# A change to a kernel

A Trainium2 kernel in raw Bass. Each change is traced through the code before it is run; then its result is given, and at the end why.

## The inputs

From the reference program:

~~~python
D_MODEL = 1024
BATCH = 1
SEQ = 256
DEPTH = 1
CHUNK = 64
EPS = 1e-6
N_BRANCH = 2
CONV_DIM = D_MODEL
CONV_WIDTH = 3
SSM_EXPAND = 2
D_SSM = SSM_EXPAND * D_MODEL
SSM_HEAD_DIM = 64
SSM_HEADS = D_SSM // SSM_HEAD_DIM
SSM_GROUPS = 8
SSM_STATE = 128
SSM_CONV_WIDTH = 4
SSM_CONV_DIM = D_SSM + 2 * SSM_GROUPS * SSM_STATE
DT_MIN = 1e-3
DT_MAX = 1e-1
D_FF = 4 * D_MODEL
N_MOD = 6
HEAD_DIM = 64
FOX_HEADS = 8
DIFF_HEADS = 4
FOX_WIDTH = FOX_HEADS * HEAD_DIM
DIFF_WIDTH = DIFF_HEADS * 2 * HEAD_DIM
MIX_WIDTH = FOX_WIDTH + DIFF_WIDTH
IN_WIDTH = 3 * FOX_WIDTH + FOX_HEADS + 3 * DIFF_WIDTH
D_FF_2 = ((8 * D_MODEL // 3 + 255) // 256) * 256
BLOCK_Q = 128
_drawn_inputs = setup_inputs
def setup_inputs(seed=0):
    out = dict(first_inputs(seed))
    for name, value in second_inputs(seed + 1).items():
        if name != "x":
            out[name + "_2"] = value
    return out
def setup_inputs(seed=0):
    import zlib
    import numpy as np
    out = dict(_drawn_inputs(seed))
    spreads = {}
    factors = {'ssm_conv_b': 8.0,
     'd_skip': 7.037,
     'ssm_norm_w': 3.275,
     'ln1_g_2': 8.0,
     'ln2_g_2': 8.0,
     'b_f_2': 8.0,
     'fox_qk_g_2': 8.0,
     'diff_qk_g_2': 8.0,
     'diff_lam_2': 3.197,
     'diff_norm_g_2': 26.428}
    for name, (base, spread) in spreads.items():
        noise = np.random.default_rng([zlib.crc32(name.encode()), seed]).standard_normal(out[name].shape)
        drawn = base * np.exp(spread * noise) if base else spread * noise
        out[name] = __import__('jax').numpy.asarray(drawn.astype(out[name].dtype))
    for name, factor in factors.items():
        out[name] = (out[name] * factor).astype(out[name].dtype)
    return out
~~~

## The kernel

This version passes the check below. Parts that the changes do not touch are left out, as marked.

~~~python
from contextlib import ExitStack
import numpy as np
import concourse.bass as bass
from concourse import mybir
F32 = mybir.dt.float32
F32R = mybir.dt.float32r
I32 = mybir.dt.int32
ALU = mybir.AluOpType
ACT = mybir.ActivationFunctionType
AX_X = mybir.AxisListType.X
P = 128
T = 256
TT = T // P
# ... lines 14 to 16 left out
NB = CW // P
DSSM = 2 * D
HEADS = 32
GROUPS = 8
HD = 64
DFF1 = 4 * D
DFF2 = 2816
EPS = 1e-6
# ... lines 25 to 30 left out
U1, YC, YS, MG, U2, HID, U3, MX, U4, HID2 = 0, 8, 16, 32, 40, 48, 80, 88, 96, 104
class Step:
    def __init__(self, kind, j, part, kts, cols, act, kt0=0, k=0, nk=1):
        self.kind, self.j, self.part, self.kts, self.cols = kind, j, part, kts, cols
# ... lines 35 to 38 left out
        self.group = 1
# ... lines 40 to 42 left out
def plan():
    steps = []
    def add(kind, j, w, r0, rows, c0, cols, act, kt0=0, k=0, nk=1):
# ... lines 46 to 71 left out
    for j in range(DFF1 // CW):
        add("up", j, "w_up", 0, D, j * CW, CW, U2)
    for j in range(4):
# ... lines 75 to 83 stand in the diff
    for j in range(DFF2 // CW):
        add("gt", j, "w_gate_2", 0, D, j * CW, CW, U4)
# ... lines 86 to 90 left out
    for s in steps:
# ... lines 92 to 94 left out
        else:
# ... lines 96 to 102 stand in the diff
    turn = 0
    spare = {}
    for n, s in enumerate(steps):
# ... lines 106 to 109 left out
        for nb in range(NB):
            at = spare.get(n, [])
            if nb < len(at) and at[nb]:
                s.banks.append(at[nb])
            else:
                s.banks.append(f"acc{turn % NACC}")
                turn += 1
# ... lines 117 to 123 stand in the diff
        counts[s.full] += 1
    return steps
def tile_rows(w, part, kts):
    name, r0, rows, c0, cols = part
    return w[name][0][r0:r0 + rows, c0:c0 + cols].reshape(kts, P, cols).transpose(1, 0, 2).reshape(P, kts * cols)
N_VEC = 3 * HEADS + 8 + 4 * HD
def param_rows(w):
    rows = np.zeros((3, P, P), np.float32)
    at = 0
# ... lines 133 to 136 left out
    at = 0
# ... lines 138 to 151 left out
def build(nc, a, out):
    steps = plan()
# ... lines 154 to 161 left out
    X0, C0, Z0, I0 = (start_of[k] for k in ("xbc", "cc", "z", "dq"))
# ... lines 163 to 172 left out
        return col_step[c - NB * NA0 - 1] + 2
# ... lines 174 to 183 stand in the diff
        stream.append(("step", n))
        for m in col_at.get(n - 4, ()):
            stream.append(("col", m))
    with ExitStack() as ctx, ExitStack() as programs:
        def sb(name, shape, dt=F32, stack=ctx):
            return stack.enter_context(nc.sbuf_tensor(name, shape, dt))
# ... lines 190 to 195 left out
        S = Sems()
# ... lines 197 to 202 left out
        arena = ExitStack()
# ... lines 204 to 210 left out
        arena = ExitStack()
# ... lines 212 to 215 left out
        arena = ExitStack()
# ... lines 217 to 219 left out
        arena = ExitStack()
        qk = sb("qk", [P, 16, T], F32, arena)
# ... lines 222 to 227 stand in the diff
        arena.close()
        sb("arena", [P, 18, D])
# ... lines 230 to 235 left out
        small = sb("small", [P, 16])
        ident = sb("ident", [P, P])
        ones = sb("ones", [P, P])
        blk64 = sb("blk64", [P, P])
        tri = sb("tri", [P, T])
# ... lines 241 to 243 left out
        pick = sb("pick", [P, HEADS], F32R)
        mask_ts = sb("mask_ts", [P, 3 * P])
        dist_ts = sb("dist_ts", [P, 3 * P])
# ... lines 247 to 249 left out
        stg = sb("stg", [P, 2, T + 3])
        cv = sb("cv", [P, 2, T])
        cct = sb("cct", [P, 2, T])
# ... lines 253 to 261 stand in the diff
        maps = sb("maps", [P, 3 * 2 * 3 * P])
# ... lines 263 to 276 stand in the diff
        dta = sb("dta", [P, TT, 2 * HEADS])
        nac = sb("nac", [P, TT, HEADS])
        hb = par_all[:, 3 * P:3 * P + 3 * HEADS].rearrange("p (a b) -> p a b", b=HEADS)
        nega = sb("nega", [P, HEADS])
# ... lines 281 to 291 stand in the diff
        ssm_w = par[:, 2, :]
# ... lines 293 to 297 left out
        NEG_LAM = small[:, 0:1]
# ... lines 299 to 333 left out
        def square_used(k):
            for n, b0, b1 in ((0, 0, KB), (1, KB, 2 * KB), (2, 2 * KB, 4 * KB), (4, 4 * KB, 5 * KB)):
                if b0 <= k < b1:
# ... lines 337 to 340 left out
                        return "xsum_done", SUMS[n]
# ... lines 342 to 349 stand in the diff
            return range(NB * (zs - 5), NB * (zs - 4)) if 5 <= zs < 13 else ()
# ... lines 351 to 353 left out
        def wait_step(eng, n):
            if steps[n].last:
                eng.wait_ge(S("acc_ready"), steps[n].g + NB)
# ... lines 357 to 389 left out
        def _(pool):
# ... lines 391 to 433 left out
            def add_squares(n, b):
                for x in range(2 if n == 2 else 1):
# ... lines 436 to 444 left out
                    pool.tensor_tensor(rt[:, x, :], first, sq[:, k % 4, :], ALU.add).then_inc(S("sq_added"), 1)
            def lo_part(i):
# ... lines 447 to 475 stand in the diff
                    if 0 <= q < HEADS:
                        pool.wait_ge(S("exp_done"), q + 1)
                        pool.wait_ge(S("sc_done"), q // 4 + 1)
                        pool.tensor_tensor(EXS[q % 4], EXS[q % 4], sc[:, q // 4 % 2, :], ALU.mult).then_inc(S("mul_done"), 1)
# ... lines 480 to 499 left out
                if s.kind == "up":
                    for nb in range(NB):
                        lo_part(HID + NB * s.j + nb)
# ... lines 503 to 511 stand in the diff
                if s.kind == "u2":
# ... lines 513 to 515 left out
        def _(act):
# ... lines 517 to 523 left out
            def hi_part(i, shift=None):
                hi, _ = dest(i)
                x = fr[:, i % NF, :]
                act.wait_ge(S("f_ready"), i + 1)
                if shift is None:
                    act.activation(hi, x, ACT.Copy).then_inc(S("act_hi"), 1)
                else:
                    act.activation(hi, x, ACT.Identity, bias=shift)
                    act.activation(x, x, ACT.Identity, bias=shift).then_inc(S("act_hi"), 1)
# ... lines 533 to 549 left out
            def inverse_root(dst, sums, n, done):
                link(act.activation(dst, sums, ACT.Ln, bias=eps[:, 0:1], scale=1.0 / n))
                act.activation(dst, dst, ACT.Exp, scale=-0.5).then_inc(S(done), 1)
# ... lines 553 to 566 left out
            def link(ins):
                chain[0] += 1
                ins.then_inc(S("act_chain"), 1)
                act.wait_ge(S("act_chain"), chain[0])
# ... lines 571 to 585 left out
            act.activation(nega[:, :], hb[:, 1, :], ACT.Exp).then_inc(S("nega"), 1)
            act.wait_ge(S("lam_dots"), 1)
            act.activation(small[:, 4:6], small[:, 2:4], ACT.Exp).then_inc(S("lam_exp"), 1)
            split_hi(0)
            for b in range(KB):
                if b == 1:
                    split_hi(1)
# ... lines 593 to 629 stand in the diff
                s = steps[n]
                if 3 <= n + 2 < NS and not split_late(n):
# ... lines 632 to 651 left out
                for nb in range(NB):
# ... lines 653 to 695 left out
                    if s.kind in ("dq", "dk", "fq", "fk"):
# ... lines 697 to 700 left out
                        act.activation(qk[:, b, :], ps, ACT.Copy).then_inc(free, 1)
                    if s.kind in ("fv", "dv"):
                        o = (4 * (s.kind == "dv")) * P + s.j * CW
                        act.activation(v[:, nb, o:o + CW], ps, ACT.Copy).then_inc(free, 1)
                    prev = steps[n - 1].kind if n else ""
                    if nb == 0 and prev in ("dq", "dk", "fq", "fk"):
# ... lines 707 to 716 stand in the diff
                        dst = xs[:, fb, :] if fb < 16 else bct[:, fb - 16, :]
                        act.wait_ge(S("conv_done"), i + 1)
                        act.activation(dst, cv[:, i % 2, :], ACT.Silu).then_inc(S("silu_done"), 1)
# ... lines 720 to 728 left out
                    if 0 <= q < HEADS:
# ... lines 730 to 742 left out
                        bank = (M1, M2)[q % 2]
# ... lines 744 to 753 stand in the diff
                if n == SOFT_AT:
                    log1p_exp_parts(dtr[:, 1:6, :], dtr[:, 0, :], 0)
# ... lines 756 to 761 left out
# ... lines 762 to 769 stand in the diff
        def _(pe):
            free = {}
            def take(bank):
                if bank in free:
                    pe.wait_ge(S(free[bank][0]), free[bank][1])
# ... lines 775 to 807 left out
            def product_part(n, nb, i):
                s = steps[n]
                H, L = operands(s.act)
# ... lines 811 to 894 left out
            def z_spread(g):
                take("M4")
                pe.wait_ge(S("zroot"), g // 4 + 1)
                for t in range(TT):
# ... lines 899 to 963 stand in the diff
                for nb in range(NB):
# ... lines 965 to 980 left out
                    slot = NB * (n - X0) + nb
# ... lines 982 to 985 left out
# ... lines 986 to 1022 stand in the diff
                        take("M3")
# ... lines 1024 to 1034 left out
                if s.kind == "dn" and s.j == 3 and s.last:
# ... lines 1036 to 1043 stand in the diff
        @block.vector
        def _(dve):
            chain = [0]
            def link(ins):
                chain[0] += 1
                ins.then_inc(S("dve_chain"), 1)
                dve.wait_ge(S("dve_chain"), chain[0])
# ... lines 1051 to 1055 left out
            def f_slot(i):
                if i >= NF:
                    dve.wait_ge(S("act_lo"), i - NF + 1)
                return fr[:, i % NF, :]
            def make_gain(n):
                link(dve.scalar_tensor_tensor(gain[:, n, :], SCL[n], 1.0, LN[n], ALU.add, ALU.mult))
            def x_norm(n):
                dve.wait_ge(S("xroot"), ROOT[n])
                m = 3 if n == 2 else n
                for b in range(KB):
                    i = NORM_U[m] + b
                    f = f_slot(i)
                    ins = dve.scalar_tensor_tensor(f, xT[:, b, :], gain[:, m, b:b + 1], M3[:, 0:T], ALU.mult, ALU.mult)
# ... lines 1069 to 1137 left out
            def yadd_slot(q):
                if q >= 3 and q % 2:
                    p = (q - 3) // 2
# ... lines 1141 to 1186 stand in the diff
            jq = 0
            for n in range(NS):
# ... lines 1189 to 1200 left out
                for nb in range(NB):
# ... lines 1202 to 1211 left out
                    if s.kind == "xbc":
# ... lines 1213 to 1215 left out
                        for tap in (2, 1, 0):
                            o = 3 - tap
                            ins = dve.scalar_tensor_tensor(cv[:, i % 2, o:T], ps[:, 0:T - o],
# ... lines 1219 to 1251 left out
                        dve.tensor_tensor(f, ps, cv[:, nb, :], ALU.mult).then_inc(S("f_ready"), 1)
# ... lines 1253 to 1273 left out
                        dve.tensor_tensor(f_slot(i), ps, gt[:, nb, :], ALU.mult).then_inc(S("f_ready"), 1)
                    if s.kind == "u2":
# ... lines 1276 to 1278 left out
                        dve.tensor_tensor(f_slot(i), ps, gt[:, nb, :], ALU.mult).then_inc(S("f_ready"), 1)
                    q = NB * (n - SCAN0) + nb
                    if 0 <= q < HEADS + 2:
# ... lines 1282 to 1309 stand in the diff
                        dve.wait_ge(S("cum_hi"), 1)
                        dve.tensor_scalar(nac[:, :, :].rearrange("p a b -> p (a b)"), M3[:, 0:TT * HEADS], -1.0, None,
                                          ALU.mult).then_inc(S("nac_done"), 1)
                        low = cum_t[HEADS:2 * HEADS, 0:T]
                        link(dve.tensor_tensor(low, M3[HEADS:2 * HEADS, T:2 * T], low.bitcast(F32), ALU.subtract))
                        dve.tensor_copy(cum_t[0:2 * HEADS, T:3 * P], cum_t[0:2 * HEADS, P:T].bitcast(F32)).then_inc(S("cum_done"), 1)
                if n == SOFT_AT:
# ... lines 1317 to 1319 left out
                    for t in range(TT):
                        ins = dve.tensor_tensor(dta[:, t, :].rearrange("p (a h) -> p a h", h=HEADS),
                                                dt_sb[:, t, :].unsqueeze(1).to_broadcast([P, 2, HEADS]),
                                                nega[:, :].unsqueeze(1).to_broadcast([P, 2, HEADS]), ALU.mult)
# ... lines 1324 to 1331 stand in the diff
                    dve.wait_ge(S("zbc_done"), g + 1)
                    dve.scalar_tensor_tensor(f_slot(YS + b), xs[:, b, :], norm_w[:, b:b + 1], M4[:, 0:T], ALU.mult,
                                             ALU.mult).then_inc(S("f_ready"), 1)
# ... lines 1335 to 1344 left out
                if s.kind == "dn" and s.j == 3 and s.last:
                    dve.wait_ge(S("col_sum"), 64 - NB * NA0)
                    make_gain(3)
                    link(dve.tensor_tensor(gain[:, 3, :], gain[:, 3, :], final_w, ALU.mult))
# ... lines 1349 to 1356 stand in the diff
                    x_norm(4)
def kernel(**inputs):
# ... lines 1359 to 1364 left out
    steps = plan()
# ... lines 1366 to 1386 left out
~~~

## The check

Each version is built for the chip and then run in the instruction-level simulator with its race detector on. The run must end, and the outputs must be finite and agree with the reference within bounds. A version can fail by a data race, a semaphore race, a deadlock, NaN or inf, wrong values, a read of memory that it has not written, or a refusal by the build. The simulator fills memory that was never written with NaN and refuses most reads of bytes that still belong to an earlier tile. The race detector takes semaphore waits and drains, with what follows from them, as order. Queue order serves between TensorE's matmuls and transposes, except in the row-tile case below; on another engine it does not order a compute instruction's write after an earlier compute instruction's read, whatever the distance. It also counts as data races, when nothing orders them, two engines on one PSUM bank and 32-partition quadrant, reads included; two matmuls from different row tiles of one tiling mode into one bank and quadrant; and two Pool instructions in which different Q7 cores both read or both write the same 16 partitions, the cores being counted from each operand's start partition. A wait on an engine's compute instruction covers its earlier compute instructions. Most reads of SBUF or PSUM bytes last written under another tensor's name are refused, padding included.

## Change 1, to the kernel above

~~~diff
--- before.py
+++ after.py
@@ -75,9 +75,9 @@
         for k in range(4):
             add("dn", j, "w_down", k * D, D, j * CW, CW, HID, k * KB, k, 4)
     w2 = "w_in_2"
-    for kind, j, c0 in (("dq", 0, 1544), ("dk", 0, 2056), ("dv", 0, 2568), ("fg", 0, 1536),
-                        ("dq", 1, 1800), ("dk", 1, 2312), ("dv", 1, 2824),
-                        ("fq", 0, 0), ("fk", 0, 512), ("fq", 1, 256), ("fk", 1, 768), ("fv", 0, 1024), ("fv", 1, 1280)):
+    for kind, j, c0 in (("dq", 0, 1544), ("dk", 0, 2056), ("fg", 0, 1536), ("dq", 1, 1800), ("dk", 1, 2312),
+                        ("fq", 0, 0), ("fk", 0, 512), ("fq", 1, 256), ("fk", 1, 768),
+                        ("dv", 0, 2568), ("dv", 1, 2824), ("fv", 0, 1024), ("fv", 1, 1280)):
         add(kind, j, w2, 0, D, c0, 8 if kind == "fg" else CW, U3)
     for j in range(4):
         add("o2", j, "w_out_2", 0, D, j * CW, CW, MX)
@@ -96,7 +96,7 @@
             s.g = prev.g
         prev = s
     for n, s in enumerate(steps):
-        if s.kind in ("dt", "up", "dq", "gt") and s.j == 0:
+        if s.kind in ("dt", "up", "dq", "o2", "gt") and s.j == 0:
             s.group = 3 if s.kind == "dt" else 2
             for m in range(1, s.group):
                 steps[n + m].group = 0
@@ -117,7 +117,7 @@
         if s.group == 3:
             spare[n + 1], spare[n + 2] = [None, "M0"], ["M1", "M2"]
         if s.group == 2:
-            spare[n + 1] = [None, "M2" if s.kind == "dq" else "M0"]
+            spare[n + 1] = [None, {"dq": "M2", "o2": "M3"}.get(s.kind, "M0")]
     counts = {True: 0, False: 0}
     for s in steps:
         s.tile = counts[s.full]
@@ -174,10 +174,12 @@
     MOD1_AT = col_ready(40)
     assert MOD1_AT <= U0 and col_ready(64) <= start_of["dq"] and col_ready(88) <= start_of["gt"]
     MOD2_AT = W0
-    tick_at = {(I0 + slot // NB, slot % NB): m
-               for m, slot in enumerate((6, 7, 9, 10, 14, 15, 16, 18, 20, 21, 22, 23, 24, 25))}
+    S_AT = {6: 0, 8: 1, 12: 2, 14: 3, 16: 4, 18: 5, 20: 6, 22: 7}
+    T_AT = {9: 0, 11: 1, 15: 2, 17: 3, 19: 4, 20: 5, 21: 6, 22: 7, 23: 8, 24: 9, 25: 10, 26: 11}
+    PV_AT = {20: (0,), 21: (1,), 22: (2,), 23: (3,), 25: (4, 5), 26: (6, 7), 27: (8, 9), 28: (10, 11)}
+    FG = start_of["fg"]
     LO_NB = 1
-    last_ticks = range(len(tick_at), 21)
+    last_slots = range(NB * 13, NB * 13 + 3)
     stream = [("ada", 0), ("ada", 1), ("ada", 2), ("step", 0), ("step", 1), ("ada", 3), ("ada", 4), ("step", 2)]\
         + [("ada", n) for n in range(5, NA0)]
     for n in range(3, NS):
@@ -222,6 +224,9 @@
         v = sb("v", [P, TT, D], F32, arena)
         mxh = sb("mxh", [P, KB, T], F32R, arena)
         mxl = sb("mxl", [P, KB, T], F32R, arena)
+        pt = sb("pt", [P, 12, 3 * P], F32, arena)
+        od = sb("od", [P, 4, T], F32, arena)
+        fcum_t = sb("fcum_t", [P, 3 * P], F32R, arena)
         arena.close()
         arena = ExitStack()
         ada_w = sb("ada_w", [P, NA0, NB, D], F32, arena)
@@ -253,9 +258,7 @@
         gt = sb("gt", [P, 2, T])
         sq = sb("sq", [P, 4, T])
         rt = sb("rt", [P, 2, T])
-        diag_a = sb("diag_a", [P, 2, 2 * P])
-        diag_b = stg[:, :, :].rearrange("p a b -> p (a b)")[:, 0:4 * P].rearrange("p (a b) -> p a b", b=2 * P)
-        DIAG = [diag_a[:, 0, :], diag_a[:, 1, :], diag_b[:, 0, :], diag_b[:, 1, :]]
+        exb = sb("exb", [P, 3 * P])
         arena = ExitStack()
         cum_t = sb("cum_t", [P, 3 * P], F32R, arena)
         arena.close()
@@ -263,14 +266,13 @@
         seg, ex, sc = (maps[:, i * 6 * P:(i + 1) * 6 * P].rearrange("p (a b) -> p a b", b=3 * P) for i in range(3))
         colw = sb("colw", [P, 2, D])
         nmx = sb("nmx", [P, 2, 2])
-        qs = sb("qs", [P, 8])
-        qr = sb("qr", [P, 8])
-        qt = sb("qt", [P, 8])
+        qr = rt[:, :, :].rearrange("p a b -> p (a b)")
+        qt = sc[:, :, :].rearrange("p a b -> p (a b)")[:, 0:2 * T]
         zr = sb("zr", [P, GROUPS, TT])
         rs = sb("rs", [P, 4, 2])
         rr = sb("rr", [P, 4, 2])
         EX = [ex[:, 0, :], ex[:, 1, :]] + [t_[:, :, :].rearrange("p a b -> p (a b)")[:, 0:3 * P] for t_ in (gt, cct)]
-        EXS = [ex[:, 0, :], ex[:, 1, :]] + [t_[:, :, :].rearrange("p a b -> p (a b)")[:, 0:3 * P] for t_ in (diag_a, rt)]
+        EXS = [ex[:, 0, :], ex[:, 1, :], exb[:, :], qr[:, 0:3 * P]]
         dtr = cct[:, :, :].rearrange("p a b -> p (a b)")[:, 0:6 * TT * HEADS]\
             .rearrange("p (a b) -> p a b", b=TT * HEADS)
         dt_sb = sb("dt_sb", [P, TT, HEADS])
@@ -281,11 +283,11 @@
         dsk = sb("dsk", [P, HEADS // 2])
         bf = par_all[:, 3 * P + 3 * HEADS:3 * P + 3 * HEADS + 8]
         lamw = par_all[:, 3 * P + 3 * HEADS + 8:3 * P + N_VEC].rearrange("p (a b) -> p a b", b=HD)
-        nlf = sb("nlf", [P, TT, 8])
         fcum = sb("fcum", [P, TT, 8])
         acc = [ctx.enter_context(nc.psum_tensor(f"acc{i}", [P, 512], F32)) for i in range(NACC)]
         M0, M1, M2, M3, M4 = (ctx.enter_context(nc.psum_tensor(f"m{i}", [P, 512], F32)) for i in range(5))
-        BANK = {f"acc{i}": b for i, b in enumerate(acc)} | {"M0": M0, "M1": M1, "M2": M2}
+        BANK = {f"acc{i}": b for i, b in enumerate(acc)} | {"M0": M0, "M1": M1, "M2": M2, "M3": M3, "M4": M4}
+        PV_BANK = ["M4"] * 4 + ["M4", "M1", "M2", "M0"]
         ln_cols, ada_b = par[:, 0, 0:16], par[:, 0, 16:112]
         conv_w, norm_w, final_w = par[:, 1, 0:24], par[:, 1, 24:40], par[:, 1, 40:48]
         ln2_cols, ssm_b, qk_gain, dn_gain = par[:, 1, 48:64], par[:, 1, 64:96], par[:, 1, 96:100], par[:, 1, 100:101]
@@ -342,8 +344,10 @@
                     return "sq_added", added_at(n, max(b, 1), x) + 1
         def product_with(w):
             return w // 2 if w < 8 else w - 4
-        def product_of(w):
-            return product_with(w) if 0 <= w < 16 and (w >= 8 or w % 2) else None
+        def weights_of(c):
+            return EX[(2 * c + 1) % 4] if c < 4 else EX[c % 4]
+        def pv_bank(c):
+            return PV_BANK[c if c < 4 else 4 + (c - 4) // 2]
         def split_late(n):
             return I0 <= n < start_of["o2"]
         def z_blocks(zs):
@@ -447,29 +451,20 @@
                 hi, lo = dest(i)
                 pool.wait_ge(S("act_hi"), i + 1)
                 pool.tensor_tensor(lo, fr[:, i % NF, :], hi.bitcast(F32), ALU.subtract).then_inc(S("act_lo"), 1)
-            def attn_tick(m):
-                w = m - 1
-                if w < 16:
-                    pool.wait_ge(S("rr_ready"), w + 1)
-                    if w >= 4:
-                        pool.wait_ge(S("tr_done"), product_with(w - 4) + 1)
-                    for t in range(TT):
-                        ins = pool.tensor_scalar(DIAG[w % 4][:, t * P:(t + 1) * P], ident[:, :], rr[:, w % 4, t:t + 1],
-                                                 None, ALU.mult)
-                    ins.then_inc(S("diag_done"), 1)
-                c = product_of(m - 5)
-                if c is not None and c >= 4 and c % 2:
-                    lo_part(MX + 4 + (c - 4) // 2)
-                c = product_of(m - 6)
-                if c is not None and c < 4:
-                    lo_part(MX + c)
+            def attn_slot(at):
+                for c in PV_AT.get(at - 2, ()):
+                    if c < 4:
+                        lo_part(MX + c)
+                for c in PV_AT.get(at, ()):
+                    if c >= 4 and c % 2:
+                        lo_part(MX + 4 + (c - 4) // 2)
             for i in range(U1, YC):
                 lo_part(i)
             for n in range(NS):
                 s = steps[n]
                 for nb in range(NB):
-                    if (n, nb) in tick_at and tick_at[n, nb]:
-                        attn_tick(tick_at[n, nb])
+                    if split_late(n):
+                        attn_slot(NB * (n - I0) + nb)
                     if s.kind == "cb":
                         lo_part(YC + NB * s.j + nb)
                     q = NB * (n - SCAN0) + nb
@@ -503,9 +498,13 @@
                 if s.kind == "dq" and s.j == 0:
                     for i in range(U3, MX):
                         lo_part(i)
+                if n == FG:
+                    pool.wait_ge(S("nlf_done"), 1)
+                    pool.tensor_copy(fcum_t[2 * HEADS:P, :], ident[2 * HEADS:P, 0:1].to_broadcast([P - 2 * HEADS, 3 * P]))\
+                        .then_inc(S("fcum_zero"), 1)
                 if s.kind == "fv" and s.j == 1:
-                    for m in last_ticks:
-                        attn_tick(m)
+                    for at in last_slots:
+                        attn_slot(at)
                 if s.kind == "gt" and s.j == 0:
                     for i in range(U4, HID2):
                         lo_part(i)
@@ -593,37 +592,45 @@
                 if b == 3:
                     split_hi(2)
                 hi_part(U1 + b, SH[0][:, b:b + 1])
-            def attn_tick(m):
-                if m < 16:
-                    b, e = m % 2, EX[m % 4]
-                    act.wait_ge(S("mx_done"), m + 1)
-                    if m >= 4:
-                        act.wait_ge(S("tr_done"), product_with(m - 4) + 1)
-                    act.activation(e[:, 0:P], seg[:, b, 0:P], ACT.Exp, bias=nmx[:, b, 0:1],
-                                   accum_out=rs[:, m % 4, 0:1])
-                    act.activation(e[:, P:3 * P], seg[:, b, P:3 * P], ACT.Exp, bias=nmx[:, b, 1:2],
-                                   accum_out=rs[:, m % 4, 1:2]).then_inc(S("ex_done"), 1)
-                c = product_of(m - 2)
-                if c is not None:
+            def attn_slot(at):
+                if at in T_AT:
+                    c = T_AT[at]
                     act.wait_ge(S("tr_done"), c + 1)
-                    if c >= 2:
-                        act.wait_ge(S("pv_done"), c - 1)
-                    act.activation(sc[:, c % 2, :], M3[:, 0:3 * P], ACT.Copy).then_inc(S("pt_done"), 1)
-                c = product_of(m - 4)
-                if c is not None and c < 4:
-                    act.wait_ge(S("o_copied"), c + 1)
-                    act.activation(sq[:, 0, :], cv[:, c % 2, :], ACT.Square).then_inc(S("osq"), 1)
-                c = product_of(m - 5)
-                if c is not None and c < 4:
-                    act.wait_ge(S("osum"), c + 1)
-                    if c:
-                        act.wait_ge(S("f_ready"), MX + c)
-                    inverse_root(sq[:, 1, :], M0[:, 0:T], P, "oroot")
-                if c is not None and c >= 4 and c % 2:
-                    hi_part(MX + 4 + (c - 4) // 2)
-                c = product_of(m - 6)
-                if c is not None and c < 4:
-                    hi_part(MX + c)
+                    act.activation(pt[:, c, :], M3[:, 0:3 * P], ACT.Copy).then_inc(S("pt_done"), 1)
+                if at - 1 in S_AT:
+                    p = S_AT[at - 1]
+                    for w in (2 * p, 2 * p + 1) if p >= 4 else (2 * p,):
+                        act.wait_ge(S("rr_ready"), w + 1)
+                        e, r = EX[w % 4], rr[:, w % 4, :]
+                        act.activation(e[:, 0:P], e[:, 0:P], ACT.Identity, scale=r[:, 0:1])
+                        act.activation(e[:, P:3 * P], e[:, P:3 * P], ACT.Identity, scale=r[:, 1:2])\
+                           .then_inc(S("p_even" if p < 4 else "p_fox"), 1)
+                if at in S_AT:
+                    for w in (2 * S_AT[at], 2 * S_AT[at] + 1):
+                        b, e = w % 2, EX[w % 4]
+                        act.wait_ge(S("mx_done"), w + 1)
+                        if w >= 4:
+                            act.wait_ge(S("tr_done"), product_with(w - 4) + 1)
+                        act.activation(e[:, 0:P], seg[:, b, 0:P], ACT.Exp, bias=nmx[:, b, 0:1],
+                                       accum_out=rs[:, w % 4, 0:1])
+                        act.activation(e[:, P:3 * P], seg[:, b, P:3 * P], ACT.Exp, bias=nmx[:, b, 1:2],
+                                       accum_out=rs[:, w % 4, 1:2]).then_inc(S("ex_done"), 1)
+                for c in PV_AT.get(at - 1, ()):
+                    if c < 4:
+                        act.wait_ge(S("osum"), c + 1)
+                        if c:
+                            act.wait_ge(S("f_ready"), MX + c)
+                        inverse_root(sq[:, 1, :], M0[:, 0:T], P, "oroot")
+                for c in PV_AT.get(at, ()):
+                    if c < 4:
+                        act.wait_ge(S("o_copied"), c + 1)
+                        act.activation(sq[:, 0, :], od[:, c, :], ACT.Square).then_inc(S("osq"), 1)
+                for c in PV_AT.get(at - 2, ()):
+                    if c < 4:
+                        hi_part(MX + c)
+                for c in PV_AT.get(at, ()):
+                    if c >= 4 and c % 2:
+                        hi_part(MX + 4 + (c - 4) // 2)
             jq = 0
             pending = []
             for n in range(NS):
@@ -707,10 +714,8 @@
                         jq += 1
                         act.wait_ge(S("qsum_done"), jq)
                         if jq > 1:
-                            act.wait_ge(S("qbc_done"), jq - 1)
-                        act.activation(qs[:, :], M0[:, 0:8], ACT.Copy).then_inc(S("qsum_read"), 1)
-                        act.wait_ge(S("qsum_read"), jq)
-                        inverse_root(qr[:, :], qs[:, :], HD, "qroot")
+                            act.wait_ge(S("qk_done"), NB * (jq - 1))
+                        inverse_root(qr, M0[:, :], HD, "qroot")
                     if X0 <= n and NB * (n - X0) + nb - 1 in range(32):
                         i = NB * (n - X0) + nb - 1
                         fb = (i + 16) % 32
@@ -744,10 +749,14 @@
                         act.activation(EXS[q % 4][:, 0:T], bank[:, 0:T], ACT.Exp, bias=nac[:, 0, q:q + 1])
                         act.activation(EXS[q % 4][:, T:T + P], bank[:, T:T + P], ACT.Exp, bias=nac[:, 1, q:q + 1])\
                            .then_inc(S("exp_done"), 1)
-                    if (n, nb) in tick_at:
-                        attn_tick(tick_at[n, nb])
+                    if split_late(n):
+                        attn_slot(NB * (n - I0) + nb)
                     if split_late(n) and nb == 0:
                         split_hi(n + 2)
+                    if n == FG + 1 and nb == 1:
+                        act.wait_ge(S("fc_done"), 1)
+                        act.activation(fcum_t[0:2 * HEADS, P:3 * P], M0[0:2 * HEADS, T:2 * T], ACT.Copy)\
+                           .then_inc(S("fcum_hi"), 1)
                     if n == SOFT_AT + 2 and nb == 0:
                         act.wait_ge(S("ac_done"), 1)
                         act.activation(cum_t[0:2 * HEADS, 0:T], M3[0:2 * HEADS, T:2 * T], ACT.Copy).then_inc(S("cum_hi"), 1)
@@ -762,8 +771,8 @@
                 if s.kind == "dn" and s.j == 3 and s.last:
                     x_norm(2)
                 if s.kind == "fv" and s.j == 1:
-                    for m in last_ticks:
-                        attn_tick(m)
+                    for at in last_slots:
+                        attn_slot(at)
                 if s.kind == "o2" and s.j == 3:
                     x_norm(4)
         @block.tensor
@@ -899,65 +908,58 @@
                     ins = pe.matmul(M4[:, t * P:(t + 1) * P], zr[:, g, t:t + 1].to_broadcast([P, P]), ident[:, :], start=True, stop=True)
                 ins.then_inc(S("zbc_done"), 1)
                 free["M4"] = ("f_ready", YS + NB * (g + 1))
-            def attn_tick(m):
-                if m < 16:
-                    bank = (M1, M2)[m % 2]
-                    if m >= 2:
-                        pe.wait_ge(S("l_done"), m - 1)
-                    if m % 4 == 0:
-                        pe.wait_ge(S("qk_done"), m + 4)
-                    if m < 8:
-                        qb, kb, o = m // 2, 4 + m // 2, HD * (m % 2)
+            def attn_slot(at):
+                if at in S_AT:
+                    p = S_AT[at]
+                    pe.wait_ge(S("qk_done"), 4 * (p // 2 + 1))
+                    if p:
+                        pe.wait_ge(S("l_done"), 2 * p)
+                    fox = p >= 4
+                    q, k = (qk[:, 8 + p - 4, :], qk[:, 12 + p - 4, :]) if fox else (qk[:, p, :], qk[:, 4 + p, :])
+                    if fox:
+                        pe.wait_ge(S("fcum_done"), 2)
+                        pe.wait_ge(S("fcum_zero"), 1)
+                        for r, bank in enumerate((M1, M2)):
+                            f = 2 * (p - 4) + r
+                            pe.matmul(bank[:, 0:3 * P], pick[:, f:f + 1].to_broadcast([P, P]), fcum_t[:, :], start=True,
+                                      stop=False)
+                    for r, bank in ((0, M1), (HD, M2)):
+                        pe.matmul(bank[:, 0:P], q[r:r + HD, 0:P], k[r:r + HD, 0:P], start=not fox, stop=not fox)
+                    for r, bank in ((0, M1), (HD, M2)):
+                        pe.matmul(bank[:, P:3 * P], q[r:r + HD, P:T], k[r:r + HD, :], start=not fox, stop=True)\
+                          .then_inc(S("s_done"), 1)
+                if at in T_AT:
+                    c = T_AT[at]
+                    if c < 4:
+                        pe.wait_ge(S("p_diff"), c + 1)
                     else:
-                        qb, kb, o = 8 + (m - 8) // 2, 12 + (m - 8) // 2, HD * (m % 2)
-                    q, k = qk[o:o + HD, qb, :], qk[o:o + HD, kb, :]
-                    fox = m >= 8
-                    pe.matmul(bank[:, 0:P], q[:, 0:P], k[:, 0:P], start=True, stop=not fox)
-                    if fox:
-                        nl = [nlf[:, t, m - 8:m - 7].to_broadcast([P, P]) for t in range(TT)]
-                        pe.wait_ge(S("nlf_done"), 1)
-                        pe.matmul(bank[:, 0:P], nl[0], tri[:, 0:P], start=False, stop=True)
-                    ins = pe.matmul(bank[:, P:3 * P], q[:, P:T], k, start=True, stop=not fox)
-                    if fox:
-                        pe.matmul(bank[:, P:3 * P], nl[0], tri[:, :], start=False, stop=False)
-                        ins = pe.matmul(bank[:, 2 * P:3 * P], nl[1], tri[:, 0:P], start=False, stop=True)
-                    ins.then_inc(S("s_done"), 1)
-                c = product_of(m - 2)
-                if c is not None:
-                    w = m - 2
-                    pe.wait_ge(S("diag_done"), w + 1)
+                        pe.wait_ge(S("p_fox"), c - 3)
                     take("M3")
-                    pair = (w - 1, w) if c < 4 else (w,)
-                    for i, t in enumerate((0, 1, 1)):
-                        for w_ in pair:
-                            ins = pe.matmul(M3[:, i * P:(i + 1) * P], EX[w_ % 4][:, i * P:(i + 1) * P],
-                                            DIAG[w_ % 4][:, t * P:(t + 1) * P], start=(w_ == pair[0]), stop=(w_ == w))
+                    for i in range(3):
+                        ins = pe.transpose(M3[:, i * P:(i + 1) * P], weights_of(c)[:, i * P:(i + 1) * P], ident[:, :])
                     ins.then_inc(S("tr_done"), 1)
                     free["M3"] = ("pt_done", c + 1)
-                c = product_of(m - 3)
-                if c is not None:
-                    pe.wait_ge(S("pt_done"), c + 1)
-                    pt = sc[:, c % 2, :]
+                group = PV_AT.get(at, ())
+                if group:
+                    name = pv_bank(group[0])
+                    take(name)
+                    pe.wait_ge(S("pt_done"), group[-1] + 1)
+                    c = group[0]
                     pe.wait_ge(S("v_out"), NB * (c // 2 + 1 if c < 4 else 2 + c // 4))
+                    for t, (o, n_) in enumerate(((0, T), (P, P))):
+                        for c in group:
+                            lo_, m, r = (512 + c * P, P, 0) if c < 4 else ((c - 4) * HD, HD, HD * (c % 2))
+                            ins = pe.matmul(BANK[name][r:r + m, o:T], v[:, t, lo_:lo_ + m], pt[:, c, t * T:t * T + n_],
+                                            start=(t == 0), stop=(t == 1))
+                            if t:
+                                ins.then_inc(S("pv_done"), 1)
+                    free[name] = ("o_copied", c + 1) if c < 4 else ("f_ready", MX + 4 + (c - 4) // 2 + 1)
+                for c in PV_AT.get(at - 1, ()):
                     if c < 4:
-                        lo_, n_, o = 512 + c * P, P, 0
-                    else:
-                        lo_, n_, o = (c - 4) * HD, HD, HD * (c % 2)
-                    if c < 4 or c % 2 == 0:
-                        take("M4")
-                    pe.matmul(M4[o:o + n_, 0:T], v[:, 0, lo_:lo_ + n_], pt[:, 0:T], start=True, stop=False)
-                    pe.matmul(M4[o:o + n_, P:T], v[:, 1, lo_:lo_ + n_], pt[:, T:T + P], start=False, stop=True)\
-                      .then_inc(S("pv_done"), 1)
-                    if c < 4:
-                        free["M4"] = ("o_copied", c + 1)
-                    elif c % 2:
-                        free["M4"] = ("f_ready", MX + 4 + (c - 4) // 2 + 1)
-                c = product_of(m - 5)
-                if c is not None and c < 4:
-                    pe.wait_ge(S("osq"), c + 1)
-                    take("M0")
-                    pe.matmul(M0[:, 0:T], ones[:, :], sq[:, 0, :], start=True, stop=True).then_inc(S("osum"), 1)
-                    free["M0"] = ("oroot", c + 1)
+                        pe.wait_ge(S("osq"), c + 1)
+                        take("M0")
+                        pe.matmul(M0[:, 0:T], ones[:, :], sq[:, 0, :], start=True, stop=True).then_inc(S("osum"), 1)
+                        free["M0"] = ("oroot", c + 1)
             jq = 0
             for n in range(NS):
                 s = steps[n]
@@ -986,37 +988,24 @@
                     if nb == 0 and n and steps[n - 1].kind in ("dq", "dk", "fq", "fk"):
                         take("M0")
                         pe.wait_ge(S("qsq"), NB * (jq + 1))
-                        for i in range(NB):
-                            for t in range(TT):
-                                c = 4 * i + 2 * t
-                                ins = pe.matmul(M0[:, c:c + 2], sq[:, 2 + i, t * P:(t + 1) * P], blk64[:, 0:P:HD],
-                                                start=True, stop=True)
                         jq += 1
-                        ins.then_inc(S("qsum_done"), 1)
+                        pe.matmul(M0[:, :], blk64[:, :], sq[:, 2:4, :].rearrange("p a b -> p (a b)"), start=True, stop=True)\
+                          .then_inc(S("qsum_done"), 1)
                         free["M0"] = ("qsum_read", jq)
-                    if nb == 1 and n and steps[n - 1].kind in ("dq", "dk", "fq", "fk"):
-                        pe.wait_ge(S("qr_ready"), jq)
-                        take("M0")
-                        for i in range(NB):
-                            for t in range(TT):
-                                c = 4 * i + 2 * t
-                                ins = pe.matmul(M0[:, i * T + t * P:i * T + (t + 1) * P],
-                                                rt[:, :, :].rearrange("p a b -> p (a b)")[:, c * HD:(c + 2) * HD], ident[:, :],
-                                                start=True, stop=True)
-                        ins.then_inc(S("qbc_done"), 1)
-                        free["M0"] = ("qk_done", NB * jq)
-                    if (n, nb) in tick_at:
-                        attn_tick(tick_at[n, nb])
-                    if s.kind == "fq" and s.j == 0 and nb == 1:
+                    if split_late(n):
+                        attn_slot(NB * (n - I0) + nb)
+                    if n == FG + 1 and nb == 1:
                         pe.wait_ge(S("nlf_done"), 1)
                         take("M0")
                         for t in range(TT):
                             o = M0[:, t * 8:(t + 1) * 8]
                             if t:
-                                pe.matmul(o, ones[:, :], nlf[:, 0, :], start=True, stop=False)
-                            ins = pe.matmul(o, tri[:, 0:P], nlf[:, t, :], start=(t == 0), stop=True)
-                        ins.then_inc(S("fc_done"), 1)
-                        free["M0"] = ("fcum_done", 1)
+                                pe.matmul(o, ones[:, :], dta[:, 0, 0:8], start=True, stop=False)
+                            pe.matmul(o, tri[:, 0:P], dta[:, t, 0:8], start=(t == 0), stop=True)
+                        pe.matmul(M0[0:2 * HEADS, T:2 * T], dta[:, 0, :], tri[:, :], start=True, stop=False)
+                        pe.matmul(M0[0:2 * HEADS, T + P:2 * T], dta[:, 1, :], tri[:, 0:P], start=False, stop=True)\
+                          .then_inc(S("fc_done"), 1)
+                        free["M0"] = ("fcum_done", 2)
                 zs = n - Z0
                 if 1 <= zs < 9:
                     if zs in (1, 5):
@@ -1036,8 +1025,8 @@
                     x_sum(2)
                     keep_busy(7)
                 if s.kind == "fv" and s.j == 1:
-                    for m in last_ticks:
-                        attn_tick(m)
+                    for at in last_slots:
+                        attn_slot(at)
                 if s.kind == "o2" and s.j == 3:
                     x_sum(4)
                     keep_busy(7)
@@ -1141,46 +1130,54 @@
                     dve.wait_ge(S("y_done"), 2 * p + 2)
                     dve.scalar_tensor_tensor(xs[:, p, :], xs[:, p, :], dsk[:, p:p + 1], M4[:, 0:T], ALU.mult,
                                              ALU.add).then_inc(S("yadd_done"), 1)
-            def attn_tick(m):
-                c = product_of(m - 6)
-                if c is not None and c < 4:
-                    dve.wait_ge(S("oroot"), c + 1)
-                    dve.scalar_tensor_tensor(f_slot(MX + c), cv[:, c % 2, :], small[:, 8:9], sq[:, 1, :], ALU.mult,
-                                             ALU.mult).then_inc(S("f_ready"), 1)
-                w = m - 1
-                if 0 <= w < 16:
-                    r = rr[:, w % 4, :]
-                    dve.wait_ge(S("ex_done"), w + 1)
-                    if w >= 4:
-                        dve.wait_ge(S("diag_done"), w - 3)
-                    ins = dve.reciprocal(r, rs[:, w % 4, :])
-                    if w < 8 and w % 2:
-                        link(ins)
-                        ins = dve.tensor_scalar(r, r, NEG_LAM, None, ALU.mult)
-                    ins.then_inc(S("rr_ready"), 1)
-                if m < 16:
-                    b = m % 2
-                    bank = (M1, M2)[b]
-                    L = seg[:, b, :]
-                    dve.wait_ge(S("s_done"), m + 1)
-                    if m < 8:
-                        slope = 2.0 ** (-8.0 * (m // 2 + 1) / 4)
-                        link_l(dve.scalar_tensor_tensor(L, dist_ts[:, :], slope, bank[:, 0:3 * P], ALU.mult, ALU.add), m)
-                    else:
-                        f = m - 8
-                        dve.scalar_tensor_tensor(L[:, 0:P], bank[:, 0:P], fcum[:, 0, f:f + 1], mask_ts[:, 0:P],
-                                                 ALU.add, ALU.add)
-                        link_l(dve.scalar_tensor_tensor(L[:, P:3 * P], bank[:, P:3 * P], fcum[:, 1, f:f + 1],
-                                                        mask_ts[:, P:3 * P], ALU.add, ALU.add), m)
-                    dve.tensor_reduce(nmx[:, b, 0:1], L[:, 0:P], AX_X, ALU.max, negate=True)
-                    dve.tensor_reduce(nmx[:, b, 1:2], L[:, P:3 * P], AX_X, ALU.max, negate=True).then_inc(S("mx_done"), 1)
-                c = product_of(m - 4)
-                if c is not None and c < 4:
-                    dve.wait_ge(S("pv_done"), c + 1)
-                    dve.tensor_copy(cv[:, c % 2, :], M4[:, 0:T]).then_inc(S("o_copied"), 1)
-                if c is not None and c >= 4 and c % 2:
-                    dve.wait_ge(S("pv_done"), c + 1)
-                    dve.tensor_copy(f_slot(MX + 4 + (c - 4) // 2), M4[:, 0:T]).then_inc(S("f_ready"), 1)
+            def attn_slot(at):
+                for c in PV_AT.get(at - 2, ()):
+                    if c < 4:
+                        dve.wait_ge(S("oroot"), c + 1)
+                        dve.scalar_tensor_tensor(f_slot(MX + c), od[:, c, :], small[:, 8:9], sq[:, 1, :], ALU.mult,
+                                                 ALU.mult).then_inc(S("f_ready"), 1)
+                for c in PV_AT.get(at, ()):
+                    if c < 4:
+                        dve.wait_ge(S("pv_done"), c + 1)
+                        dve.tensor_copy(od[:, c, :], M4[:, 0:T]).then_inc(S("o_copied"), 1)
+                    elif c % 2:
+                        dve.wait_ge(S("pv_done"), c + 1)
+                        dve.tensor_copy(f_slot(MX + 4 + (c - 4) // 2), BANK[pv_bank(c)][:, 0:T]).then_inc(S("f_ready"), 1)
+                if at - 2 in S_AT and S_AT[at - 2] < 4:
+                    c = S_AT[at - 2]
+                    even, odd, r = EX[2 * c % 4], EX[(2 * c + 1) % 4], rr[:, (2 * c + 1) % 4, :]
+                    dve.wait_ge(S("rr_ready"), 2 * c + 2)
+                    dve.wait_ge(S("p_even"), c + 1)
+                    dve.scalar_tensor_tensor(odd[:, 0:P], odd[:, 0:P], r[:, 0:1], even[:, 0:P], ALU.mult, ALU.add)
+                    dve.scalar_tensor_tensor(odd[:, P:3 * P], odd[:, P:3 * P], r[:, 1:2], even[:, P:3 * P], ALU.mult,
+                                             ALU.add).then_inc(S("p_diff"), 1)
+                if at - 1 in S_AT:
+                    for w in (2 * S_AT[at - 1], 2 * S_AT[at - 1] + 1):
+                        r = rr[:, w % 4, :]
+                        dve.wait_ge(S("ex_done"), w + 1)
+                        ins = dve.reciprocal(r, rs[:, w % 4, :])
+                        if w < 8 and w % 2:
+                            link(ins)
+                            ins = dve.tensor_scalar(r, r, NEG_LAM, None, ALU.mult)
+                        ins.then_inc(S("rr_ready"), 1)
+                if at in S_AT:
+                    for m in (2 * S_AT[at], 2 * S_AT[at] + 1):
+                        b = m % 2
+                        bank = (M1, M2)[b]
+                        L = seg[:, b, :]
+                        dve.wait_ge(S("s_done"), m + 1)
+                        if m < 8:
+                            slope = 2.0 ** (-8.0 * (m // 2 + 1) / 4)
+                            link_l(dve.scalar_tensor_tensor(L, dist_ts[:, :], slope, bank[:, 0:3 * P], ALU.mult, ALU.add), m)
+                        else:
+                            f = m - 8
+                            dve.scalar_tensor_tensor(L[:, 0:P], bank[:, 0:P], fcum[:, 0, f:f + 1], mask_ts[:, 0:P],
+                                                     ALU.add, ALU.add)
+                            link_l(dve.scalar_tensor_tensor(L[:, P:3 * P], bank[:, P:3 * P], fcum[:, 1, f:f + 1],
+                                                            mask_ts[:, P:3 * P], ALU.add, ALU.add), m)
+                        dve.tensor_reduce(nmx[:, b, 0:1], L[:, 0:P], AX_X, ALU.max, negate=True)
+                        dve.tensor_reduce(nmx[:, b, 1:2], L[:, P:3 * P], AX_X, ALU.max, negate=True)\
+                           .then_inc(S("mx_done"), 1)
             def link_l(ins, m):
                 ins.then_inc(S("l_done"), 1)
                 dve.wait_ge(S("l_done"), m + 1)
@@ -1282,28 +1279,29 @@
                         yadd_slot(q)
                     prev = steps[n - 1] if n else None
                     if nb == 1 and prev and prev.kind in ("dq", "dk", "fq", "fk"):
-                        dve.wait_ge(S("qbc_done"), jq)
+                        jq += 1
+                        dve.wait_ge(S("qroot"), jq)
+                        ins = dve.scalar_tensor_tensor(qt, M0[:, :], HD * EPS, qr, ALU.add, ALU.mult)
+                        ins.then_inc(S("qsum_read"), 1)
+                        dve.wait_ge(S("qsum_read"), jq)
+                        link(dve.scalar_tensor_tensor(qt, qt, -0.5 / HD, qr, ALU.mult, ALU.mult))
+                        link(dve.scalar_tensor_tensor(qr, qt, 1.5, qr, ALU.add, ALU.mult))
                         base, gcol = {"dq": (0, small[:, 7:8]), "dk": (4, qk_gain[:, 3:4]), "fq": (8, small[:, 6:7]),
                                       "fk": (12, qk_gain[:, 1:2])}[prev.kind]
                         for half in range(NB):
                             b = base + NB * prev.j + half
-                            dve.scalar_tensor_tensor(qk[:, b, :], qk[:, b, :], gcol, M0[:, half * T:(half + 1) * T], ALU.mult, ALU.mult)\
+                            dve.scalar_tensor_tensor(qk[:, b, :], qk[:, b, :], gcol, rt[:, half, :], ALU.mult, ALU.mult)\
                                .then_inc(S("qk_done"), 1)
-                    if (n, nb) in tick_at:
-                        attn_tick(tick_at[n, nb])
-                    if nb == 0 and prev and prev.kind in ("dq", "dk", "fq", "fk"):
-                        jq += 1
-                        dve.wait_ge(S("qroot"), jq)
-                        link(dve.scalar_tensor_tensor(qt[:, :], qs[:, :], HD * EPS, qr[:, :], ALU.add, ALU.mult))
-                        link(dve.scalar_tensor_tensor(qt[:, :], qt[:, :], -0.5 / HD, qr[:, :], ALU.mult, ALU.mult))
-                        wide = [t_[:, :].unsqueeze(2).to_broadcast([P, 8, HD]) for t_ in (qt, qr)]
-                        dve.scalar_tensor_tensor(rt[:, :, :].rearrange("p a (b c) -> p (a b) c", c=HD), wide[0], 1.5,
-                                                 wide[1], ALU.add, ALU.mult).then_inc(S("qr_ready"), 1)
-                    if s.kind == "fq" and s.j == 0 and nb == 1:
-                        dve.wait_ge(S("fc_done"), 1)
+                    if split_late(n):
+                        attn_slot(NB * (n - I0) + nb)
+                    if n == FG + 1 and nb == 1:
+                        dve.wait_ge(S("fcum_hi"), 1)
                         dve.tensor_scalar(fcum[:, :, :].rearrange("p a b -> p (a b)"), M0[:, 0:16], -1.0, None, ALU.mult)\
                            .then_inc(S("fcum_done"), 1)
-                        dve.wait_ge(S("fcum_done"), 1)
+                        low = fcum_t[HEADS:2 * HEADS, P:3 * P]
+                        link(dve.tensor_tensor(low, M0[HEADS:2 * HEADS, T:2 * T], low.bitcast(F32), ALU.subtract))
+                        dve.tensor_copy(fcum_t[0:2 * HEADS, 0:P], fcum_t[0:2 * HEADS, P:2 * P].bitcast(F32))\
+                           .then_inc(S("fcum_done"), 1)
                     if split_late(n) and nb == LO_NB:
                         split_lo(n + 2)
                     if n == SOFT_AT + 2 and nb == 0:
@@ -1324,8 +1322,10 @@
                     ins.then_inc(S("dta_done"), 1)
                 if s.kind == "fg":
                     softplus(dtr[:, 1:6, 0:16], dtr[:, 0, 0:16], 1, -1.0)
-                    dve.tensor_copy(nlf[:, :, :].rearrange("p a b -> p (a b)"), dtr[:, 5, 0:16])\
-                       .then_inc(S("nlf_done"), 1)
+                    link(dve.memset(dta[:, :, :], 0.0))
+                    for o in (0, HEADS):
+                        ins = dve.tensor_copy(dta[:, :, o:o + 8], dtr[:, 5, 0:16].rearrange("p (t h) -> p t h", h=8))
+                    ins.then_inc(S("nlf_done"), 1)
                 zs = n - Z0
                 for b in z_blocks(zs):
                     g = b // NB
@@ -1349,8 +1349,8 @@
                     x_norm(2)
                     final_norm()
                 if s.kind == "fv" and s.j == 1:
-                    for m in last_ticks:
-                        attn_tick(m)
+                    for at in last_slots:
+                        attn_slot(at)
                 if s.kind == "o2" and s.j == 3:
                     dve.wait_ge(S("col_sum"), 88 - NB * NA0)
                     make_gain(4)
~~~

### Trace

1. Hunks in order.
- plan: step order becomes dq0, dk0, fg, dq1, dk1, fq0, fk0, fq1, fk1, dv0, dv1, fv0, fv1. o2 is grouped by two with spare bank M3.
- Tables: `S_AT`, `T_AT`, `PV_AT`, `FG`, `last_slots` replace `tick_at`.
- Arena: `pt`, `od`, `fcum_t` added. `diag_a`, `qs`, `nlf` removed, `exb` added; `qr` aliases `rt`, `qt` aliases `sc`. `BANK` gains M3 and M4; `PV_BANK` is new.
- Pool: `attn_slot`, and a zero fill of `fcum_t` rows 64–127.
- ACT: `attn_slot`, root over M0, `fcum_hi`.
- PE: paired scores, transposes, grouped PV, one qsum matmul, cumulative matmuls.
- DVE: `attn_slot`, Newton step on 512 columns, `fcum`, `dta` reuse.

2. Space. The arena holds qk 16, v 8, mxh 8, mxl 8, pt 18, od 4 and fcum_t 1.5 KiB, 63.5 KiB in all, inside `sb("arena", [P, 18, D])` of 72 KiB. Outside it, `exb` adds 1.5 KiB and `diag_a` frees 2 KiB. Space closes.

3. Slots: dq0 0–1, dk0 2–3, fg 4–5, dq1 6–7, dk1 8–9, fq0 10–11, fk0 12–13, fq1 14–15, fk1 16–17, dv0 18–19, dv1 20–21, fv0 22–23, fv1 24–25, tail 26–28. Does the fg step run both halves, now that it does dk0's norm? The old `tick_at` had slots 6 and 7, which fell in fg as step I0+3, so those loop bodies ran there. Closed.

4. q/k norm. PE writes M0[:, 0:512], exactly one bank. ACT `inverse_root(qr, M0[:, :], HD, "qroot")` reads it, DVE waits `qroot` and reads M0, then increments `qsum_read`, which `free["M0"]` names. ACT and DVE never read M0 together. Is `rt` overwritten early? ACT waits `qk_done >= NB * (jq - 1)`, so both halves have been read. The algebra gives qr·(1.5 − 0.5·(mean+eps)·qr²), correct. The self wait on `qsum_read` and the links order each DVE read after its write.

5. Score readiness. DVE's `qk_done` reaches 4 at slot 5, 8 at slot 11, 12 at slot 15 and 16 at slot 19. The S waits are 4 (slots 6, 8), 8 (12, 14), 12 (16, 18) and 16 (20, 22). All are met by earlier DVE code. At p=0, M2 last held dk0's second half. `qk_done` 4 follows `qroot` 2, which ACT issues after evacuating dk0, so M2 is free.

6. Score flags. For fox the K=128 matmul opens 0:3P with `start=True`, and both q·k pieces use `start=not fox`, which is False, so they add. For diff the second `start=True` clears bits but not the finished data in 0:P, as the Trainium skill's PSUM page states. That page also says the last-matmul flag has no observable effect on hardware, so on the chip the 0:P piece without a stop is harmless; the P:3P piece after it in the same bank has `stop=True`. Do row tiles collide? Rows 0–63 go only to M1 and rows 64–127 only to M2, and the K=128 matmul belongs to another tiling mode. Closed.

7. Forget sums. fg's `memset` of `dta` is linked, then columns 0:8 and 32:40 are copied, so all 64 columns are written. At slot 7 PE waits `nlf_done` and takes M0 (`qsum_read` 2, DVE slot 5). ACT copies rows 0–63 to `fcum_t[.., P:3P]`; DVE waits `fcum_hi`, forms the residual in rows 32–63, links, and copies columns P:2P into 0:P. Pool writes rows 64–127 from `ident[64:, 0:1]`, which is zero off the diagonal. Every byte that the S matmul reads is written, and it waits `fcum_done` 2 and `fcum_zero` 1. `pick`'s fill is left out; its full-height use rests on lines not printed.

8. Does the Pool fill clash with earlier Pool writes to the same arena bytes from other Q7 cores? It starts at partition 64, so core numbering differs. `pool.wait_ge(S("nlf_done"), 1)` puts it after fg's products, behind the earlier phase's matmuls and the waits those needed. Ordered. Its operand is SBUF, legal for GpSimd.

9. EX reuse. Exp w waits `tr_done` for w−4: w=4 needs 1 (T slot 9), w=8 needs 3 (slot 15), w=13 needs 6 (slot 20), w=15 needs 8 (slot 22). In slots 20 and 22 ACT handles the transpose copy before Exp, and those transposes need `p_fox` 2 and 4 from ACT slots 17 and 19 and, through `take("M3")`, `pt_done` 5 and 7 from ACT slots 19 and 21. No cycle.

10. Scaling. ACT in-place Identity waits `rr_ready`, which follows `ex_done`, so the Exp write has landed. DVE for c=0 at slot 8 waits `rr_ready` 2 and `p_even` 1, writes EX[1], and PE's transpose at slot 9 waits `p_diff` 1. For c=4, weights EX[0] are w=8 and `p_fox` 1; for c=11, EX[3] is w=15 and `p_fox` 8. Counts agree. seg, nmx and rs are reused only after DVE waited `ex_done` one slot before; a later `rr` write waits an `ex_done` that covers ACT's earlier scale reads.

11. PV. Transposed columns are k0×q0, k0×q1, k1×q1, matching `pt[:, c, 0:T]` and `[T:T+P]`. `v_out` waits 2, 2, 4, 4, 6, 6, 8, 8 match dv0, dv1, fv0, fv1. Heads c=4 and 5 use partitions 0–63 and 64–127, so their starts clear different quadrants.

12. Does PV at slot 26 overwrite M1 before DVE has read score 14? `take("M1")` does not name `l_done`. In the same slot PE first runs T c=11, which waits `p_fox` 8; that needs `rr_ready` 16, after `l_done` 16 on DVE. This also covers M2 at slot 27. Closed by `pe.wait_ge(S("p_fox"), c - 3)`.

13. Diff outputs, slots 20–25. DVE copies M4 to `od`, ACT squares, PE sums in the next slot, ACT takes the root, DVE scales in the slot after. In slot 22 ACT's root for c=1 waits `f_ready` MX+1, which DVE issues first in slot 22 after `oroot` 1 from slot 21. The Square at 21 overwrites `sq[:, 0]` only after ACT waited `osum` 1. In slot 25 MX+3 precedes MX+4 on DVE, ACT and Pool, so the ordered semaphores hold.

14. End. M0 at slot 28 takes `oroot` 4; all three engines run 26–28 after fv1. o2's spare M3 is guarded by `pt_done` 12. o2_1's weights are split under n = fv1 (`split_hi(n + 2)`), ahead of the grouped product. How `x_sum(4)` takes M3 is left out.

15. No fault survives. The riskiest new access is PV into M1 and M2 after the scores, closed by the `p_fox` 8 wait. The forecast is a pass, with residual risk in `pick`'s fill and the grouped o2 code that is not printed.

Verdict before the run: it passes the check (chance of passing: 77 in 100).

### Result

The version passed the check. It also gave the right result on a Trainium2 chip.

## Why change 1 passed

A near version failed with a data race:

~~~text
RaceCondition: Single-core race (core 0)
WRITE(cv) without proper synchronization with prior op READ(cv) which is DVE instruction #740, but this WRITE is only synchronized with DVE instructions through #736.
Prior Instruction I-12205 : DVE TensorScalarPtr wait:S[act_lo]>=85 out=[dt.float32@fr_set:[[1024, 128], [1, 256]]] in=[dt.float32@cv_set:[[512, 128], [1, 256]], dt.float32@small_set+8:[[16, 128], [1, 1]], dt.float32@sq_set+256:[[1024, 128], [1, 256]]] op0=AluOpType.mult reverse0=False op1=AluOpType.mult reverse1=False apply_transpose=False is_tensor_scalar_addr=False is_scalar_tensor_tensor=True is_tensor_tensor_scan=False negate_second_output=False  update:S[f_ready]++1
[cut]
~~~

From that version to this one (the hunks that bear on the fault; 2 others are left out):

~~~diff
--- before.py
+++ after.py
@@ -226,4 +226,5 @@
         mxl = sb("mxl", [P, KB, T], F32R, arena)
         pt = sb("pt", [P, 12, 3 * P], F32, arena)
+        od = sb("od", [P, 4, T], F32, arena)
         fcum_t = sb("fcum_t", [P, 3 * P], F32R, arena)
         arena.close()
@@ -624,5 +625,5 @@
                     if c < 4:
                         act.wait_ge(S("o_copied"), c + 1)
-                        act.activation(sq[:, 0, :], cv[:, c % 2, :], ACT.Square).then_inc(S("osq"), 1)
+                        act.activation(sq[:, 0, :], od[:, c, :], ACT.Square).then_inc(S("osq"), 1)
                 for c in PV_AT.get(at - 2, ()):
                     if c < 4:
@@ -1134,10 +1135,10 @@
                     if c < 4:
                         dve.wait_ge(S("oroot"), c + 1)
-                        dve.scalar_tensor_tensor(f_slot(MX + c), cv[:, c % 2, :], small[:, 8:9], sq[:, 1, :], ALU.mult,
+                        dve.scalar_tensor_tensor(f_slot(MX + c), od[:, c, :], small[:, 8:9], sq[:, 1, :], ALU.mult,
                                                  ALU.mult).then_inc(S("f_ready"), 1)
                 for c in PV_AT.get(at, ()):
                     if c < 4:
                         dve.wait_ge(S("pv_done"), c + 1)
-                        dve.tensor_copy(cv[:, c % 2, :], M4[:, 0:T]).then_inc(S("o_copied"), 1)
+                        dve.tensor_copy(od[:, c, :], M4[:, 0:T]).then_inc(S("o_copied"), 1)
                     elif c % 2:
                         dve.wait_ge(S("pv_done"), c + 1)
~~~

The easiest place to break was the buffer for the diff-head outputs. DVE copies M4 into it, ACT squares it, and two slots after the copy DVE reads it again: `scalar_tensor_tensor(f_slot(MX + c), od[:, c, :], small[:, 8:9], sq[:, 1, :], ...)`.

The near version used `cv[:, c % 2, :]`, so head c+2 rewrote head c's half. Slots 20 to 23 carry c = 0 to 3. In slot 22 DVE first reads c=0's buffer for the product, then copies c=2. Nothing between them waits for that read: `pv_done` for c=2 and PE's `take` on `o_copied` go back to earlier copies. Queue order on DVE does not order a write after an earlier read; that rule comes from the stated check.

The message fits: the prior read is a DVE TensorScalarPtr with inputs `cv`, `small+8` and `sq+256`, and the write is synchronized only through #736, not #740. The writer is not printed; it is likely the `tensor_copy` into `cv`.

Here `od` is `[P, 4, T]`, indexed by c, so each of the four heads has its own slice, written once. No later head's copy meets the read. Two other hunks also differ between the versions; they are not printed here.

The trace in hindsight. The forecast was right. Step 13 covers the decisive place but closes on "the ordered semaphores hold" and `osum` for `sq[:, 0]`; it never says that `od` has one slice per head, which is what removes the write after read. Step 15 then ranks PV into M1 and M2 as riskiest.

What step 13 does say, of `f_ready` MX+1 in slot 22 and of `osum` 1, is true. Step 14 is false in "all three engines run 26–28 after fv1": four do, since Pool, ACT, PE and DVE each loop over `last_slots`. Step 10's "one slot before" fails for p=2: its scores come in slot 12, while DVE waited `ex_done` for p=1 in slot 9; the order still holds.

The result settles the doubts over `pick`'s fill (step 7) and grouped o2 with M3 (step 14), both resting on left-out lines, for the simulator and the chip run.

To carry over. When a result buffer is read again slots later on the engine that refills it, check that a wait covers that last read, or that each item has its own slice, since DVE queue order does not count as order there.
